# A change to a kernel

A Trainium2 kernel in raw Bass. Each change is traced through the code before it is run; then its result is given, and at the end why.

## The inputs

From the reference program:

~~~python
D_MODEL = 1024
BATCH = 1
SEQ = 512
DEPTH = 1
N_META = 16
D_MIX = 2 * D_MODEL
D_SSD = D_MIX // 2
SSD_HEAD_DIM = 64
SSD_HEADS = D_SSD // SSD_HEAD_DIM
SSD_GROUPS = 2
SSD_HEADS_PER_GROUP = SSD_HEADS // SSD_GROUPS
SSD_STATE = 128
SSD_CONV = 4
SSD_CHUNK = 256
D_XBC = D_SSD + 2 * SSD_GROUPS * SSD_STATE
D_S5 = D_MIX - D_SSD
S5_GROUP_WIDTH = 16
S5_GROUPS = D_S5 // S5_GROUP_WIDTH
S5_STATE = 64
D_FF = 4 * D_MODEL
D_IN_PROJ = D_SSD + D_XBC + SSD_HEADS + D_S5
NORM_EPS = 1e-5
DT_MIN = 0.001
DT_MAX = 0.1
_first_inputs = first_inputs
_narrow_inputs = first_inputs
DEPTH_2 = 2
CTX_LEN = 256
GRID_W = 64
CONV_DIM = 512
CONV_K = 31
NA_HEADS = 8
HEAD_DIM = 64
NA_DIM = NA_HEADS * HEAD_DIM
NA_KH_MAX = 8
NA_KW = 16
ROPE_THETA = 10000.0
FFN_DIM = 2816
FFN_CONV_K = 3
N_BRANCH = 2
EPS = 1e-6
GLU_END = 2 * CONV_DIM
QKV_END = GLU_END + 3 * NA_DIM
IN_DIM = QKV_END + N_BRANCH * D_MODEL
_drawn_inputs = setup_inputs
def setup_inputs(seed=0):
    out = dict(first_inputs(seed))
    for name, value in second_inputs(seed + 1).items():
        if name != "x":
            out[name + "_2"] = value
    return out
def setup_inputs(seed=0):
    import zlib
    import numpy as np
    out = dict(_drawn_inputs(seed))
    spreads = {}
    factors = {'lam_re': 6.675,
     'ctx_2': 2.748,
     'norm1_g_2': 8.0,
     'conv_dw_b_2': 8.0,
     'conv_ln_g_2': 8.0,
     'conv_ln_b_2': 8.0,
     'na_rpb_2': 8.0,
     'norm2_g_2': 6.392,
     'ffn_dw_b_2': 6.896,
     'final_norm_g_2': 2.837}
    for name, (base, spread) in spreads.items():
        noise = np.random.default_rng([zlib.crc32(name.encode()), seed]).standard_normal(out[name].shape)
        drawn = base * np.exp(spread * noise) if base else spread * noise
        out[name] = jnp.asarray(drawn.astype(out[name].dtype))
    for name, factor in factors.items():
        out[name] = (out[name] * factor).astype(out[name].dtype)
    return out
~~~

## The kernel

This version passes the check below. Parts that the changes do not touch are left out, as marked.

~~~python
import itertools
import math
import numpy as np
import concourse.bass as bass
import concourse.mybir as mybir
from concourse.alu_op_type import AluOpType as ALU
F32 = mybir.dt.float32
F32R = mybir.dt.float32r
ACT = mybir.ActivationFunctionType
AX = mybir.AxisListType
P = 128
DM = 1024
NT = DM // P
SEQ, N_META = 512, 16
TM = SEQ + N_META
HALF = TM // 2
SSD_HEADS, HEAD, STATE = 16, 64, 128
XBC_TILES = (DM + 4 * STATE) // P
CHUNK = 128
NCH = 5
FRONT = NCH * CHUNK - TM
S5_G, S5_H, S5_P = 64, 16, 64
LB = 8
NB = TM // LB
NB0 = N_META // LB
NPAIR = S5_G // 2
NBW = NB - 1
S5_KEPT = (2 * 16 + 2 * 9 + 2 * 8 + 1) * NPAIR
FF1 = 4 * DM
CTX = 256
CONV, KTAP = 512, 31
PADT = KTAP // 2
POOL_TAPS = 22
PHASES_DVE = 3
NH, DH = 8, 64
FF2_TILES = 22
CHUNKS2 = [(0, 8), (8, 8), (16, 6)]
GW, GH = 64, 8
NEG = -1e30
ROUND = 12582912.0
TWO_PI_HI, TWO_PI_LO = 6.28125, 2 * math.pi - 6.28125
R = 4
CREDIT = 4
U_U, U_DT, U_XBC, U_Z = 0, 8, 9, 21
U_OUT1, U_GLU, U_OUT2, U_FF = 29, 37, 53, 61
# ... lines 46 to 52 stand in the diff
N_LAYER = 20 + 24 + 8 + 16 + 8 + 16 + 8 + 12 + 8
N_WHOLE = 52
N_UNITS = N_B1 + N_WHOLE + 2 * N_LAYER + 8
WHOLE = (N_B1, N_B1 + N_WHOLE)
WIN_AT = [0, 1, 3, 4]
MIX = {2: (4, 0), 3: (5, 1)}
VEC = {}
def vec_layout():
    at = 0
    for name, n in ([("g_mix", 8), ("cw0", 12), ("cw1", 12), ("cw2", 12), ("cw3", 12), ("cb", 12),
                     ("dtb", 1), ("alog", 1), ("dskip", 8), ("g_ssd", 8), ("b_glu", 16), ("g_s5", 8),
                     ("g_mlp", 8), ("g_final", 8), ("gf2", 8), ("c", 16), ("eps5", 1), ("eps6", 1), ("halfpi", 1), ("one", 1)]
                    + [(f"{n}{l}", k) for l in range(2) for n, k in
                       (("bada", 48), ("n1", 8), ("n2", 8), ("dw", 4 * KTAP), ("dwb", 4), ("lng", 4), ("lnb", 4),
                        ("fw0", 44), ("fw1", 44), ("fw2", 44), ("fb", 44))]):
        VEC[name] = (at, n)
        at += n
    return at
NVEC = vec_layout()
CONST = {"ident": 0, "ones": 128, "ones512": 256, "tri": 384, "rot": 512, "cos": 640, "sin": 1152, "keep": 1664}
NCONST = 1664 + NCH * CHUNK
class Steps:
    def __init__(self, sem, names, first=0):
        self.sem, self.names, self.n = sem, names, len(names)
        self.first, self.taken = first, 0
    def part(self, passes):
        s = Steps(self.sem, self.names, self.taken)
        self.taken += passes
        return s
    def credit(self, eng):
        eng.nop().then_inc(self.sem, CREDIT * self.n)
    def past(self, step, i=0, back=0):
        return (i + (self.first + CREDIT - back)) * self.n + self.names.index(step) + 1
def build(nc, A, out, ud, yd, pd):
    base, K = 16640, 1024
    def at(name, shape, offset, dt=F32):
        assert base + offset + int(np.prod(shape[1:])) * 4 <= 229368, name
        return nc.alloc_sbuf_tensor_at(name, shape, dt, offset=base + offset, align_bytes=4)
    def sem(name):
        return nc.alloc_semaphore(name)
    def steps(name, *names):
        s = Steps(sem(name), names)
        every_steps.append(s)
# ... lines 96 to 176 left out
    def split_hi(act, g, i=0, rb=0):
        if g >= N_UNITS or whole(g):
            return
        s, rnd = slot(g, i, rb)
        act.wait_ge(landed[s], (raw_round(g, i, rb) + 1) * 16)
        act.wait_ge(unit_done[s], rnd + 1)
        act.activation(whi[:, s], wraw[:, s], ACT.Copy).then_inc(hi_done[s], 1)
# ... lines 184 to 194 left out
    def act_units(act, U, n, per=4):
        def body(i):
            for j in range(per):
                split_hi(act, U + j + R, i, per // R)
# ... lines 199 to 209 left out
    def pe_unit(pe, g, i, rb, xh, xl, T, nk=8, dual=False, wide=False, c0=0, more=None, half=None):
# ... lines 211 to 213 left out
        def product(w, x, kt, start, stop):
# ... lines 215 to 217 left out
            if more:
                last = second(pe, s, w, more[x is xl], kt, start, stop)
# ... lines 220 to 238 left out
    def pe_quad(pe, g, i, rb, xh, xl, T, nk=8, hi=None, lo=None, wide=False, c0=0, more=None, between=None, held=None, early=None):
        tail = nk - 2
        def product(j, w, x, kt, start=False, stop=False):
# ... lines 242 to 244 left out
            if more:
                last = second(pe, s, w, more[x is xl], kt, start, stop)
# ... lines 247 to 348 left out
    def norm_first_act(act):
        n = NORM["mix"]
        norm_root_act(act, n, TM, "eps5")
        for g in range(R - 1):
            split_hi(act, g)
        for kt in range(NT):
            norm_hi_act(act, n, kt, TM)
            if kt == 1:
                split_hi(act, R - 1)
# ... lines 358 to 503 left out
    def proj_act(act):
        for m in range(NT):
# ... lines 506 to 511 left out
            split_hi(act, U_U + m + R)
# ... lines 513 to 518 left out
        split_hi(act, U_DT + R)
# ... lines 520 to 527 left out
        for m in range(XBC_TILES):
# ... lines 529 to 534 left out
            split_hi(act, U_XBC + m + R)
# ... lines 536 to 538 left out
        for m in range(NT):
# ... lines 540 to 542 left out
            if m < R:
                split_hi(act, U_Z + m + R)
# ... lines 545 to 565 left out
            o = cac[:, j % 2]
            for k in range(3):
                ins = dve.scalar_tensor_tensor(o, cin[:, j % 2, k:k + TM], col(f"cw{k}", m), o, ALU.mult, ALU.add)
                if k < 2:
                    dve.drain()
            ins.then_inc(s_conv.sem, 1)
            dve.drain()
        for c in range(PHASES_DVE):
            s5_phases(dve, c)
    s_cs = sem("silu_c")
    ar = at("ar", [P, 512], O_C + 4 * CONST["keep"])
    s_ar = sem("ada_rows_zeroed")
    f_c, f_r = steps("ada_turned", "cols"), steps("ada_scalar", "rows", "ada")
    def ada_pe(pe, first, last):
        for u in range(first, last):
            j = u % 16
            s, rnd = ada_slot(u)
            if j == 0 and u > ADA_SSD:
                pe.wait_ge(f_r.sem, f_r.past("rows", u // 16 - 1))
            pe.wait_ge(ada_landed[s], (rnd + 1) * 16)
            w = wada[:, s].rearrange("p (k a) m -> p k (a m)", k=2)
            for h in range(2):
                kt, part = divmod(2 * j + h, 4)
                ins = pe.matmul(ps[32 * part:32 * part + 2, 3, :], cs[:, kt], w[:, h], start=kt == 0, stop=kt == 7)
            ins.then_inc(ada_used, 1)
    def ada_rows(act, a):
        act.wait_ge(ada_used, 16 * a + 16)
        act.wait_ge(f_c.sem, f_c.past("cols", a, 1))
        for part in range(4):
            h = slice(32 * part, 32 * part + 2)
            ins = act.activation(ar[h], ps[h, 3, :], ACT.Copy)
        ins.then_inc(f_r.sem, 1)
    def turned_bank(a):
        return 3 if a < ADA_SSD // 16 else 0
    def ada_cols(act, a):
        act.wait_ge(f_c.sem, f_c.past("cols", a))
        cols = ps[:, turned_bank(a), 0:32].rearrange("p (j a c) -> p a j c", j=4, a=4)
        act.activation(mod[:, :].rearrange("p l m c -> p (l m c)")[:, 32 * a:32 * a + 32].rearrange("p (a j c) -> p a j c", a=4, j=4),
                       cols, ACT.Copy).then_inc(f_r.sem, 1)
    def ada_turn(pe, a):
        pe.wait_ge(f_r.sem, f_r.past("rows", a))
        pe.wait_ge(f_r.sem, f_r.past("ada", a, 1))
        pick = ident.rearrange("p (a b) -> p a b", a=4)[:, :, 0:2]
# ... lines 609 to 615 stand in the diff
            b = colr(f"bada{l}", 48).unsqueeze(2).to_broadcast([P, 48, 2])
            dve.tensor_tensor(mod[:, l], mod[:, l], b, ALU.add)
        dve.drain()
        for l in range(2):
            for k, off in ((0, 8), (1, 32)):
                g = colr(f"n{k + 1}{l}", 8).unsqueeze(2).to_broadcast([P, 8, 2])
                dve.tensor_scalar(gm[:, l, k], mod[:, l, off:off + 8], 1.0, None, ALU.add)
                dve.drain()
                dve.tensor_tensor(gm[:, l, k], gm[:, l, k], g, ALU.mult)
        dve.drain()
    Y = at("Y", [P, NT, SEQ], O_HC)
    XS = O_HC + 16 * K
    xdt = at("xdt", [P, 16, HEAD], XS)
    xe = at("xe", [P, 16, HEAD], XS + 4096)
    btok = at("btok", [P, 2, STATE], XS + 8192)
    cbm = at("cbm", [P, 2, CHUNK], XS + 9216)
    st = at("st", [P, 2, 16, HEAD], XS + 10240)
    ce = at("ce", [P, 16, CHUNK], XS + 18432)
    eb = at("eb", [P, 16, CHUNK], XS + 26624)
    assert XS + 26624 == O_HH + K
    wd = at("wd", [P, 2, 16, CHUNK], O_H)
    d_pro, d_scal, d_exps = (steps("ssd_chunk_sums", "pro"), steps("ssd_scalars", "scal"), steps("ssd_decays", "exps"))
    d_xt, d_tb, d_bc, d_y, d_st = (steps("ssd_x_turned", "xt"), steps("ssd_b_turned", "tb"), steps("ssd_rows", "bc"),
                                   steps("ssd_y", "y"), steps("ssd_states", "st"))
    d_min, d_yv, d_xe, d_cb, d_wm, d_sv = (steps("ssd_clamped", "min"), steps("ssd_y_read", "yv"), steps("ssd_x_to_end", "xe"),
                                           steps("ssd_cb_masked", "cb"), steps("ssd_weights", "wm"), steps("ssd_state", "sv"))
    d_eb, d_w, d_bt, d_sd = (steps("ssd_growth", "eb"), steps("ssd_decayed", "w"), steps("ssd_b_kept", "bt"),
                             steps("ssd_state_decayed", "sd"))
    d_ce, d_gp, d_gd, d_sq = (steps("ssd_c_scaled", "ce"), steps("ssd_gated", "g"), steps("ssd_last_gated", "g"),
                              steps("ssd_squares", "sq"))
    d_ph, d_pp = sem("s5_phases_kept"), sem("s5_last_phases_kept")
    def chunk(c):
        return slice(c * CHUNK, (c + 1) * CHUNK)
    def heads_of(q):
        return slice(4 * q, 4 * q + 4)
    def group(g):
        return slice(8 * g, 8 * g + 8)
    def ssd_prologue_pe(pe):
        all_freed(pe, U_OUT1)
        pe.wait_ge(s_dtd.sem, s_dtd.past("dt"))
        for c in range(NCH):
            for k in range(2):
                pe.transpose(ps[:, 3, 64 + 32 * c + 16 * k:80 + 32 * c + 16 * k], ad[:, k, chunk(c)], ident[0:16, 0:16])
# ... lines 659 to 706 left out
    def ssd_pe(pe):
        ssd_prologue_pe(pe)
        ssd_turn_pe(pe, 0)
        for c in range(1, NCH):
            a = 16 * (c - 1)
            ada = lambda b, e: ada_pe(pe, a + b, a + e) if c < NCH - 1 else None
            ssd_rows_pe(pe, c, 0)
            ssd_rows_pe(pe, c, 1)
            if c > 1:
                ada_turn(pe, c - 2)
                ssd_y_pe(pe, c - 1, 0)
                pe.wait_ge(f_r.sem, f_r.past("ada", c - 2))
# ... lines 719 to 721 left out
            ada(0, 2)
            ssd_rows_pe(pe, c, 2)
            ada(2, 4)
# ... lines 725 to 727 left out
            ada(4, 8)
# ... lines 729 to 731 left out
            ada(8, 14)
            if c < NCH - 1:
                ssd_state_pe(pe, c)
            ada(14, 16)
# ... lines 736 to 764 left out
    def ssd_act(act):
# ... lines 766 to 769 left out
        for c in range(1, NCH):
            for g in range(2):
                ssd_grow_act(act, c, 2 * g)
                ssd_grow_act(act, c, 2 * g + 1)
                if c > 1 and g == 0:
                    ada_cols(act, c - 2)
# ... lines 776 to 779 left out
            if c < NCH - 1:
                ada_rows(act, c - 1)
            if c > 1:
                ssd_square_act(act, c - 1)
            if c == NCH - 1:
                act.wait_ge(ada_used, ADA_SSD)
                for g in range(U_OUT1, U_OUT1 + R):
                    split_hi(act, g)
# ... lines 788 to 890 left out
    def add_pe(pe, U, n, xh, xl, T, nk=8, hi=None, lo=None, more=None):
        pe_quad(pe, U, 0, 0, xh, xl, T, nk, hi=hi, lo=lo, more=more)
        loop(pe, n - 1, lambda i: [pe_unit(pe, U + R + j, i, 1, xh, xl, T, nk, more=more) for j in range(4)])
# ... lines 894 to 918 left out
    def add_norm_act(act, U, n, src, T):
        added = lambda e, kt: e.wait_ge(acc_free[(U + kt) % R], read_out(U + kt))
        root_ahead(act)
        for m in range(NT):
            split_hi(act, U + m + R)
# ... lines 924 to 975 left out
    f_tab, f_v, f_l = steps("s5_tables", "tab"), steps("s5_scan", "rot", "sp"), steps("s5_lo", "lo")
    f_hd, f_w, f_y = steps("s5_head", "bat", "k"), steps("s5_states", "w"), steps("s5_output", "y")
# ... lines 978 to 1081 left out
    def s5_load(sp, i):
        if i >= 3:
            sp.wait_ge(f_y.sem, f_y.past("y", i - 3))
        for k in range(LB):
            sp.dma_start(u3[i % 3][16 * k:16 * k + 16], ud[i].rearrange("(g h) (k c) -> k h g c", g=8, k=LB)[k]).then_inc(s_u3[i % 3], 16)
    def y_way(i):
        return 2 if i == NT - 1 else i % 2
    def s5_y_back(eng, i):
        eng.wait_ge(s_yw[y_way(i)], 128 * (1 if i == NT - 1 else i // 2 + 1))
        if i >= 2:
            eng.wait_ge(f_l.sem, f_l.past("lo", i - 2))
        eng.dma_start(yf[:, i % 2], yd[i % 2]).then_inc(s_yr[i], 16)
    def s5_tables(dve, i):
# ... lines 1095 to 1097 left out
                          d5[:, 8 * i:8 * i + 8].unsqueeze(2).to_broadcast([16, 8, 16]), ALU.mult)
        b = cab[:, i % 2]
        def product(o, n, x, w, neg):
            ta, tb, tc, td = (t[:, 0:4 * n * 16].rearrange("p (q k h) -> p q k h", q=4, k=n) for t in (t1, t2, t3, t4))
            xx = tuple(v.unsqueeze(2).to_broadcast([P, 4, n, 16]) for v in x)
            ww = tuple(v.rearrange("p k q -> p q k").unsqueeze(3).to_broadcast([P, 4, n, 16]) for v in w)
            dve.tensor_tensor(ta, xx[0], ww[0], ALU.mult)
            dve.tensor_tensor(tb, xx[1], ww[1], ALU.mult)
            dve.tensor_tensor(tc, xx[0], ww[1], ALU.mult)
            dve.tensor_tensor(td, xx[1], ww[0], ALU.mult)
            dve.drain()
            if neg:
                dve.wait_ge(f_y.sem, f_y.past("y", i, 2))
            dve.tensor_tensor(o[:, 0], ta, tb, ALU.subtract)
            if neg:
                ins = dve.scalar_tensor_tensor(o[:, 1].rearrange("p q k h -> p (q k h)"), tc.rearrange("p q k h -> p (q k h)"),
                                               -1.0, td.rearrange("p q k h -> p (q k h)"), ALU.mult, ALU.subtract)
            else:
                ins = dve.tensor_tensor(o[:, 1], tc, td, ALU.add)
            dve.drain()
            return ins
        product(ba, 8, (s5bar[:, 0, pr], s5bar[:, 1, pr]), (s5pwr[:, 0, :, pr], s5pwr[:, 1, :, pr]), False)
        product(b, 9, (cc5[:, 0, pr], cc5[:, 1, pr]), (s5pw[:, 0, :, pr], s5pw[:, 1, :, pr]), True).then_inc(f_tab.sem, 1)
    def s5_scan(dve, i):
        pr = slice(4 * i, 4 * i + 4)
        dve.wait_ge(f_w.sem, f_w.past("w", i))
        if i == 2 * PHASES_DVE:
            dve.wait_ge(d_pp, 1)
        n = 8 * NBW
        e = tuple(ej[:, r, pr].unsqueeze(1).to_broadcast([P, 2, 4, NBW]) for r in range(2))
        w = ps[:, 4:6, 0:4 * NBW].rearrange("p r (q c) -> p r q c", q=4)
        ta, tb = (t[:, 0:n].rearrange("p (r q c) -> p r q c", r=2, q=4) for t in (t1, t2))
        dve.tensor_tensor(ta, w, e[0], ALU.mult)
        dve.tensor_tensor(tb, w, e[1], ALU.mult).then_inc(f_v.sem, 1)
        dve.drain()
        dve.tensor_tensor(vv[:, 0], ta[:, 0], tb[:, 1], ALU.add)
        dve.tensor_tensor(vv[:, 1], ta[:, 1], tb[:, 0], ALU.subtract)
        dve.drain()
        dve.tensor_tensor_scan(sv[:, :].rearrange("p r q c -> p (r q c)"), dec[:, i % 2].rearrange("p r q c -> p (r q c)"),
                               vv[:, :].rearrange("p r q c -> p (r q c)"), 0.0, ALU.mult, ALU.add)
        dve.drain()
        ta, tb = (t[:, 0:8 * (NBW - 1)].rearrange("p (r q c) -> p r q c", r=2, q=4) for t in (t1, t2))
        e = tuple(ej[:, r, pr, 1:].unsqueeze(1).to_broadcast([P, 2, 4, NBW - 1]) for r in range(2))
# ... lines 1141 to 1146 stand in the diff
    def s5_lo(dve, i):
        dve.wait_ge(f_h.sem, f_h.past("hi", i))
        dve.tensor_tensor(hlo[:, i], yf[:, i % 2], hhi[:, i].bitcast(F32), ALU.subtract).then_inc(f_l.sem, 1)
    def s5_begin_dve(dve):
        dve.memset(dec[:, :, :, :, 0], 0.0)
        dve.memset(mt[:, :], 0.0).then_inc(s_m0, 1)
    def s5_dve(dve):
        for i in range(NT):
            s5_scan(dve, i)
            if i + 2 < NT:
                s5_tables(dve, i + 2)
            if i >= 2:
                s5_lo(dve, i - 2)
        s5_lo(dve, NT - 2)
# ... lines 1161 to 1167 stand in the diff
        last.then_inc(f_hd.sem, 1)
    def kernel_out(i, p, g):
        if g and i:
            return ps[0:16, 6 + p // 2, 256 + p % 2 * P:256 + (p % 2 + 1) * P]
        return ps[0:16, head_bank(i) + 2 + g, p * P:(p + 1) * P]
    def s5_k_pe(pe, i):
        pe.wait_ge(f_a.sem, f_a.past("kac", i, 1))
        if i >= 2:
            pe.wait_ge(f_g.sem, f_g.past("g", i - 2))
        def lags(p, r):
            for g in range(2):
                h = slice(64 * g, 64 * g + 64)
                last = pe.matmul(kernel_out(i, p, g), ba[h, r, p, LB - 1],
                                 cab[h, i % 2, r, p, 0:8].rearrange("p k h -> p (k h)"), start=r == 0, stop=r == 1)
            return last
        for p in range(4):
            lags(p, 0)
            for g in range(2):
                pe.matmul(kernel_out(i, p, g)[:, 0:16], ident[0:16, 0:16], dd[:, i % 2, 2 * p + g], start=False, stop=False)
            last = lags(p, 1)
        last.then_inc(f_hd.sem, 1)
    def s5_w_pe(pe, i):
        pe.wait_ge(f_a.sem, f_a.past("bat", i))
        pe.wait_ge(f_v.sem, f_v.past("rot", i, 1))
        pe.wait_ge(s_u3[i % 3], 128 * (i // 3 + 1))
        for p in range(4):
            for r in range(2):
                for g in range(2):
                    last = pe.matmul(ps[64 * g:64 * g + 64, 4 + r, p * NBW:(p + 1) * NBW],
                                     bat[:, r, p, 64 * g:64 * g + 64], u3[i % 3][:, 2 * p + g, 0:NBW], start=True, stop=True)
        last.then_inc(f_w.sem, 1)
    def s5_y_pe(pe, i, between):
        n = NBW - 1
        pe.wait_ge(f_v.sem, f_v.past("sp", i))
        pe.wait_ge(f_g.sem, f_g.past("g", i, 1))
        pe.wait_ge(f_a.sem, f_a.past("kac", min(i + 1, NT - 1)))
        for p in range(4):
            for r in range(2):
                for half in range(2):
                    for g in range(2):
                        h = slice(64 * g, 64 * g + 64)
                        pe.matmul(ps[64 * half:64 * half + 64, 6 + g, p * n:(p + 1) * n],
                                  cab[h, i % 2, r, p, 1 + 4 * half:5 + 4 * half].rearrange("p k h -> p (k h)"), spv[h, r, p],
                                  start=p == 0 and r == 0, stop=False)
        between()
        pe.wait_ge(f_d[i % 2], 128 * (i // 2 + 1))
        for p in range(4):
            for g in range(2):
                for half in range(2):
                    last = pe.matmul(ps[64 * half:64 * half + 64, 6 + g, p * n:(p + 1) * n],
                                     mt[:, i % 2, 2 * p + g, 64 * half:64 * half + 64], u3[i % 3][:, 2 * p + g, NB0:], start=False, stop=p == 3)
        last.then_inc(f_y.sem, 1)
    def s5_pe(pe):
        pe.wait_ge(s_m0, 1)
        s5_w_pe(pe, 0)
        all_freed(pe, U_GLU)
        s5_bat_pe(pe, 1)
        s5_k_pe(pe, 1)
        for i in range(NT):
# ... lines 1227 to 1238 stand in the diff
                s5_bat_pe(pe, i + 2)
                s5_k_pe(pe, i + 2)
            more(6, 8)
    def head_bank(i):
        return 0 if i else 4
    def s5_bat_act(act, i):
        b = head_bank(i)
        act.wait_ge(f_hd.sem, f_hd.past("bat", i))
        for r in range(2):
            act.activation(dec[:, i % 2, r, :, 1:], s5m8[:, 4 * i:4 * i + 4].unsqueeze(2).to_broadcast([P, 4, NBW - 1]), ACT.Copy)
        act.activation(bat[:, :], ps[:, b:b + 2].rearrange("p r (q m) -> p r q m", q=4), ACT.Copy).then_inc(f_a.sem, 1)
    def s5_kernel_act(act, i):
        b = head_bank(i)
        act.wait_ge(f_hd.sem, f_hd.past("k", i))
        if i >= 2:
            act.wait_ge(f_d[i % 2], 128 * (i // 2))
        k = ka[i % 2][:, :].rearrange("p (q g) k h -> p g q (k h)", g=2)
        if i:
            act.activation(k[:, 0], ps[0:16, b + 2].rearrange("p (q m) -> p q m", q=4), ACT.Copy)
            ins = act.activation(k[:, 1].rearrange("p (a q) m -> p a q m", a=2),
                                 ps[0:16, 6:8, 256:512].rearrange("p a (q m) -> p a q m", q=2), ACT.Copy)
        else:
            ins = act.activation(k, ps[0:16, b + 2:b + 4].rearrange("p g (q m) -> p g q m", q=4), ACT.Copy)
        ins.then_inc(f_a.sem, 1)
    def s5_move(act, i):
        act.wait_ge(f_a.sem, f_a.past("kac", i))
        for k in range(LB):
            act.dma_start(mt[16 * k:16 * k + 16, i % 2, :, 16 * k:],
                          ka[i % 2][:, :, 0:LB - k].rearrange("p g k h -> p g (k h)")).then_inc(f_d[i % 2], 16)
    def s5_hi(act, i):
        act.wait_ge(s_yr[i], 16)
        act.activation(hhi[:, i], yf[:, i % 2], ACT.Copy).then_inc(f_h.sem, 1)
    def s5_y_out(eng, i):
        eng.wait_ge(f_g.sem, f_g.past("g", i))
        if i >= 2:
            eng.wait_ge(s_yr[i - 2], 16)
        for k in range(LB):
            eng.dma_start(yd[i % 2].rearrange("(g h) (k c) -> k h g c", g=8, k=LB)[k], yk[16 * k:16 * k + 16, i % 2]).then_inc(s_yw[y_way(i)], 16)
    def s5_act(act):
        act.wait_ge(s_m0, 1)
        for i in range(2):
            s5_bat_act(act, i)
            s5_kernel_act(act, i)
            s5_move(act, i)
# ... lines 1283 to 1308 stand in the diff
    def glu_hi_pe(pe, kt):
        if kt == 1:
            pe.wait_ge(f_r.sem, f_r.past("ada", N_ADA // 16 - 1))
        pe.wait_ge(f_h.sem, f_h.past("hi", kt))
    def glu_act(act):
        act.wait_ge(f_l.sem, f_l.past("lo", NT - 1))
        n = NORM["s5"]
        out_done = lambda e, kt: e.wait_ge(acc_free[(U_GLU + 2 * kt) % R], read_out(U_GLU + 2 * kt))
        src = lambda kt: s5o[:, kt]
        for m in range(NT):
            g = U_GLU + 2 * m
            split_hi(act, g + R)
            s, rnd = slot(g + 1)
            act.wait_ge(unit_done[s], rnd + 2)
            act.wait_ge(acc_free[g % R], read_out(g, 0, 0, 1))
            act.activation(sgl[:, m % 2], ps[:, s, :], ACT.Sigmoid, bias=col("b_glu", m + 8)).then_inc(acc_free[s], 1)
            split_hi(act, g + 1 + R)
            if m:
                out_done(act, m - 1)
                raw_hi_act(act, n, m - 1, src, g1("g_s5"), xah)
                norm_square(act, n, m - 1, src, SEQ, out_done)
        out_done(act, NT - 1)
        raw_hi_act(act, n, NT - 1, src, g1("g_s5"), xah)
        norm_square(act, n, NT - 1, src, SEQ, out_done)
        norm_root_act(act, n, SEQ, "eps5")
    def glu_dve(dve):
        n, src = NORM["s5"], lambda kt: s5o[:, kt]
        for m in range(NT):
            g = U_GLU + 2 * m
            s, rnd = slot(g)
            dve.wait_ge(unit_done[s], rnd + 2)
            dve.wait_ge(acc_free[(g + 1) % R], read_out(g + 1))
            ins = dve.scalar_tensor_tensor(s5o[:, m].rearrange("p (c k) -> p k c", k=LB), ps[:, s, :].rearrange("p (k c) -> p k c", k=LB),
                                           col("b_glu", m), sgl[:, m % 2].rearrange("p (k c) -> p k c", k=LB), ALU.add, ALU.mult)
            ins.then_inc(acc_free[s], 1)
            if m:
                raw_lo_dve(dve, n, m - 1, src, g1("g_s5"), xah, xal)
                norm_add(dve, n, m - 1, SEQ)
        dve.drain()
        raw_lo_dve(dve, n, NT - 1, src, g1("g_s5"), xah, xal)
        norm_add(dve, n, NT - 1, SEQ)
        norm_rec_dve(dve, n, SEQ)
    def out2_act(act):
        n = NORM["mlp"]
        added = lambda e, kt: e.wait_ge(acc_free[(U_OUT2 + kt) % R], read_out(U_OUT2 + kt))
        for m in range(NT):
            split_hi(act, U_OUT2 + m + R)
# ... lines 1356 to 1410 left out
    def mlp_act(act, context):
        act.dma_start(resc[:, :], A["ctxT"]).then_inc(s_c, 16)
        first = NORM["c0a"]
        def chunk(c):
            for m in range(8):
# ... lines 1416 to 1418 left out
                split_hi(act, U_FF + m + R, c, 4)
# ... lines 1420 to 1423 left out
            if c is not LAST:
                for m in range(8):
                    split_hi(act, U_FF + 8 + m + R, c, 4)
# ... lines 1427 to 1429 left out
        for m in range(R):
            split_hi(act, N_B1 - 8 + m + R)
# ... lines 1432 to 1572 left out
    def kv_act(act, p, then):
# ... lines 1574 to 1576 left out
        for j in range(4):
# ... lines 1578 to 1582 left out
            split_hi(act, p.U + j + R)
        for j in range(4):
# ... lines 1585 to 1588 left out
            split_hi(act, g + R)
# ... lines 1590 to 1742 left out
    def evac_act(act, p, g):
# ... lines 1744 to 1763 left out
        split_hi(act, g + R)
# ... lines 1765 to 1792 left out
    def mix_act(act, p):
        T = p.T
        for m in range(4):
            g = p.U + 2 * m
            split_hi(act, g + R)
# ... lines 1798 to 1801 left out
            split_hi(act, g + 1 + R)
# ... lines 1803 to 1845 left out
    def post_dve(dve, p, i):
# ... lines 1847 to 1849 left out
        if k == 2:
            v = ps[:, 3, 0:p.T].rearrange("p (b d) -> p b d", d=P)
            if p.lat:
                dve.tensor_copy(vT[:, 0:2], v[:, 0:2])
                dve.tensor_copy(vT[:, 4:6], v[:, 2:4])
                for m_, (lo, hi) in MIX.items():
# ... lines 1856 to 1859 left out
        else:
# ... lines 1861 to 1867 left out
            else:
# ... lines 1869 to 1873 left out
                for m_, (lo, hi) in MIX.items():
# ... lines 1875 to 2091 left out
    def merge_act(act, p, then=None):
# ... lines 2093 to 2096 left out
        split_hi(act, p.U + 36 + R)
        for m in range(NT):
            if m + 1 < NT:
                split_hi(act, p.U + 37 + m + R)
# ... lines 2101 to 2130 left out
    def ffn_pe(pe, p, q):
        for U, D, t0, n in ffn_units(p):
            up = U if t0 else U + R
            more = (xchi, xclo) if q else None
# ... lines 2135 to 2139 left out
            loop(pe, (D - up) // R, lambda i: [pe_unit(pe, up + j, i, 1, xah, xal, p.T, more=more) for j in range(4)])
# ... lines 2141 to 2144 left out
            elif q:
                add_pe(pe, D, 2, h2hi, h2lo, p.T, n, more=(h2hi[:, :, SEQ:], h2lo[:, :, SEQ:]), **ready)
# ... lines 2147 to 2163 left out
    def last_down_pe(pe, D, nk, T, ready):
        c1 = passes[2]
        hi, lo = h2hi[:, :, SEQ:], h2lo[:, :, SEQ:]
        pe_quad(pe, D, 0, 0, h2hi, h2lo, T, nk, more=(hi, lo), **ready)
# ... lines 2168 to 2173 left out
    def last_down_act(act, D):
# ... lines 2175 to 2177 left out
        for j in range(R):
            split_hi(act, D + j + R)
# ... lines 2180 to 2186 left out
        split_hi(act, U_KV)
        norm_root_act(act, n, CTX, "eps6")
        for kt in range(NT):
            norm_hi_act(act, n, kt, CTX, c1.modv(0), (xkhi, xklo))
            if kt == 3:
                split_hi(act, U_KV + 1)
        split_hi(act, U_KV + 2)
        split_hi(act, U_KV + 3)
# ... lines 2195 to 2227 left out
    def out_latent_act(act, p, q):
# ... lines 2229 to 2231 left out
        for m in range(R):
            split_hi(act, p.U + 44 + m + R)
# ... lines 2234 to 2236 left out
        for m in range(NT):
            if m >= R:
                split_hi(act, p.U + 44 + m + R)
# ... lines 2240 to 2254 left out
    def ffn_act(act, p, q):
# ... lines 2256 to 2258 left out
        for U, D, t0, n in ffn_units(p):
# ... lines 2260 to 2262 left out
            for m in range(n):
                t, j = t0 + m, m % 2
                for k, name in enumerate("ag"):
# ... lines 2266 to 2275 left out
                    split_hi(act, g + R)
# ... lines 2277 to 2332 left out
    def out_context_act(act, p, then):
# ... lines 2334 to 2337 left out
        for m in range(R, NT):
            split_hi(act, p.U + 44 + m + R)
# ... lines 2340 to 2361 left out
    with nc.Block() as block:
        @block.sync
        def _(sp):
            sp.dma_start(pm[:, 0:3], A["s5_lam"]).then_inc(s_5in, 16)
            for h in range(4):
                sp.dma_start(xin[:, 2 * h:2 * h + 2], A["x0T"][:, 2 * h:2 * h + 2]).then_inc(s_in[h], 16)
            def load(g, row, i=0, rb=0):
                s = g % R
                if whole(g - R):
                    sp.wait_ge(unit_done[s], slot(g, i, rb)[1] + 1)
                elif g >= R:
                    sp.wait_ge(lo_done[s], freed_round(g, i, rb))
                sp.dma_start(wraw[:, s], A["stream"][row]).then_inc(landed[s], 16)
            def segment(g, row, n):
                loop(sp, n // R, lambda i: [load(g + j, i * R + (row + j), i, 1) for j in range(R)])
                for j in range(n - n % R, n):
                    load(g + j, row + j)
            sp.dma_start(vec[:, :], A["vecs"]).then_inc(s_cst, 16)
            for g in range(R):
                load(g, g)
            sp.dma_start(bin5[:, :], A["s5_bc"][:, 0:2]).then_inc(s_5b, 16)
            sp.dma_start(cst[:, 256:], A["consts"][:, 256:]).then_inc(s_more, 16)
            segment(R, R, U_OUT1 - R)
            sp.wait_ge(e_pv.sem, e_pv.past("kept"))
            sp.wait_ge(e_pa.sem, e_pa.past("mag"))
            sp.dma_start(pd, kept[:, :]).then_inc(s_kept, 16)
            segment(U_OUT1, U_OUT1, R)
            def unit_worked(sp, g):
                s, rnd = slot(g)
                sp.wait_ge(unit_done[s], rnd + 2)
            def load_ada(u):
                s, rnd = ada_slot(u)
                if u == ADA_SSD:
                    sp.wait_ge(ada_used, ADA_SSD)
                if u < RA:
                    unit_worked(sp, U_Z + R + (s - U_Z) % R)
                elif u < ADA_SSD or u >= ADA_SSD + RA:
                    sp.wait_ge(ada_used, u - RA + 1)
                else:
                    unit_worked(sp, U_OUT1 + R + (s - U_OUT1) % R)
                sp.dma_start(wada[:, s], A["w_ada"][u]).then_inc(ada_landed[s], 16)
            for u in range(ADA_SSD):
                load_ada(u)
            segment(U_OUT1 + R, U_OUT1 + R, R)
            sp.wait_ge(s_kept, 16)
            sp.wait_ge(n_lo.sem, n_lo.past("lo", 2 * NT - 1))
            sp.wait_ge(d_sq.sem, d_sq.past("sq", NCH - 2))
            sp.dma_start(ks[:, :], pd).then_inc(s_back, 16)
            sp.dma_start(cc5[:, :], A["s5_bc"][:, 2:4]).then_inc(s_5c, 16)
            sp.wait_ge(n_sum.sem, n_sum.past("sum", NORM["ssd"]))
            sp.dma_start(d5[:, :], A["s5_d"]).then_inc(s_5c, 16)
            for b in range(2):
                sp.wait_ge(s_uw[b], 16 * (NT // 2))
            for i in range(2):
                s5_load(sp, i)
            for i in range(NT):
                n = ADA_S5[i] if i + 1 < NT else 0
                for j in range(min(n, 4)):
                    load_ada(ADA_AT[i] + j)
                if i + 2 < NT:
# ... lines 2422 to 2429 stand in the diff
            segment(N_B1, N_B1, R)
            segment(N_B1 + R, N_B1 + R, N_WHOLE - R)
            segment(WHOLE[1], N_B1, R)
            segment(WHOLE[1] + R, N_B1 + R, N_LAYER - R)
            for j in range(8):
                load(U_KV + j, N_B1 + N_LAYER + 8 + 3 * (j % 4) + 1 + j // 4)
            segment(U_KV + 8, N_B1 + N_LAYER, N_LAYER)
            for kt in range(0, NT, 2):
                sp.wait_ge(n_fin.sem, n_fin.past("fin", NT + kt + 1))
                sp.dma_start(out[:, kt:kt + 2], res[:, kt:kt + 2]).then_inc(s_out, 16)
            sp.wait_ge(s_out, 16 * (NT // 2))
        @block.tensor
        def _(pe):
            pe.wait_ge(s_cst, 32)
            keep_busy(pe, 5, 4)
            norm_sums_pe(pe, NORM["mix"], TM)
            keep_busy(pe, 5, 1)
            norm_rows_pe(pe, NORM["mix"], TM)
            keep_busy(pe, 5, 3)
            proj_pe(pe)
            ssd_pe(pe)
            keep_busy(pe, 5, 4)
            raw_pe(pe, U_OUT1, "ssd", hhi, hlo, lambda: raw_sums_ssd(pe), lambda: s5_first_pe(pe))
            s5_pe(pe)
            add_pe(pe, U_GLU, 4, hhi, hlo, SEQ, hi=lambda pe, kt: glu_hi_pe(pe, kt),
                   lo=lambda pe, kt: pe.wait_ge(f_l.sem, f_l.past("lo", kt)))
            raw_pe(pe, U_OUT2, "s5", xah, xal, lambda: norm_sums_pe(pe, NORM["s5"], SEQ))
            keep_busy(pe, 5, 4)
            mlp_pe(pe)
            for p in passes:
                if p.key == "c1":
                    kv_pe(pe, p, passes[3])
                    continue
                mix_pe(pe, p)
                merge_pe(pe, p)
                if p.one:
                    pe_quad(pe, p.U + 44, 0, 0, m1, mlo, p.T, hi=lambda pe, kt: pe.wait_ge(p.m_w.sem, p.m_w.past("w", kt)))
                    norm_rows_pe(pe, passes[1].norm(0), SEQ)
                    for j in range(R):
                        pe_unit(pe, p.U + 48 + j, 0, 0, m1, mlo, p.T)
                elif p.l == 0:
                    out_latent_pe(pe, p, passes[0])
                    ffn_pe(pe, p, passes[0])
# ... lines 2473 to 2535 left out
            dve.wait_ge(s_5c, 32)
            s5_tables(dve, 0)
            for m in range(R, NT - 1):
                add_unit_dve(dve, U_OUT1 + m, 0, 0, m, res, SEQ, r=r)
            dve.drain()
            s5_tables(dve, 1)
            add_unit_dve(dve, U_OUT1 + NT - 1, 0, 0, NT - 1, res, SEQ, r=r)
            dve.drain()
            s5_dve(dve)
            ada_dve(dve)
            glu_dve(dve)
            out2_dve(dve)
            mlp_dve(dve, passes[0])
            for p in passes:
                if p.key == "c1":
                    kv_dve(dve, p, passes[3])
                    continue
                mix_dve(dve, p)
                merge_dve(dve, p, passes[1])
                if p.one:
                    out_context_dve(dve, p, passes[1])
                elif p.l == 0:
                    out_latent_dve(dve, p, passes[0])
                    ffn_dve(dve, p, passes[0])
                else:
                    add_norm_dve(dve, p.U + 44, p.norm(1), p.res, p.T, gate=p.modv(2))
                    norm_all("dve", p, 1)(dve)
                    ffn_dve(dve, p, None)
            norm_dve(dve, NORM["final2"], rsrc, SEQ, g1("gf2"), split=False)
        @block.gpsimd
        def _(pool):
            early = [e_pa, e_pv, n_acc, n_sq, n_sum]
            for s in early + [s for s in every_steps if s not in early]:
                s.credit(pool)
            for s in range(R):
                pool.nop().then_inc(unit_done[s], 1)
                pool.nop().then_inc(acc_free[s], 1)
            for g in range(R):
                split_lo(pool, g)
            pool_units(pool, U_U, 2)
            split_lo(pool, U_DT + R)
            pool_units(pool, U_XBC, 4)
            ssd_pool(pool)
# ... lines 2579 to 2585 stand in the diff
            for p in passes:
                if p.key == "c1":
                    pool_units(pool, p.U, 2)
                else:
                    mix_pool(pool, p)
                    if p.one:
                        for j in range(R):
                            split_lo(pool, WHOLE[1] + j)
                    else:
                        pool_units(pool, p.U + 36, 20 if p is passes[-1] else 21)
def consts():
    c = np.zeros((P, NCONST), np.float32)
    i = np.arange(P)
    c[:, CONST["ident"]:][:, :P] = np.eye(P)
    c[:, CONST["ones"]:][:, :P] = 1 / DM
    c[:, CONST["ones512"]:][:, :P] = 1 / CONV
    c[:, CONST["tri"]:][:, :P] = i[:, None] <= i[None, :]
    r = np.zeros((P, P))
    for m in range(P):
        if m % 32 < 16:
            r[m + 16, m] = -1
        else:
            r[m - 16, m] = 1
    c[:, CONST["rot"]:][:, :P] = r
    half = DH // 2
    inv = (np.float32(10000.0) ** (-np.arange(0, half, 2, dtype=np.float32) / half)).astype(np.float32)
    t = np.arange(SEQ)
    pos = np.where((i % DH < half)[:, None], (t // GW)[None], (t % GW)[None]).astype(np.float32)
    ang = (pos * inv[i % 16][:, None]).astype(np.float32)
    c[:, CONST["cos"]:][:, :SEQ] = np.cos(ang)
    c[:, CONST["sin"]:][:, :SEQ] = np.sin(ang)
    c[0:16, CONST["keep"]:] = np.arange(NCH * CHUNK) % CHUNK != 0
    return c
def tiles(w):
    k, m = w.shape
    return w.reshape(k // P, P, m // P, P).transpose(2, 1, 0, 3)
def rows_of_512(w):
    n, k, m = w.shape
    w = w.reshape(n, k // P, P, m // 2048, 4, 512).transpose(0, 3, 1, 4, 2, 5)
    return w.reshape(-1, 2, P, 512).transpose(0, 2, 1, 3).reshape(-1, P, 8, P)
def unit_stream(a):
    units = []
    def add(w):
# ... lines 2629 to 2709 left out
def window_bias(rpb):
    tile0 = [np.arange(16 * t, 16 * t + 16) for t in range(4)]
    stored = [tile0[0], tile0[1], None, None, tile0[2], tile0[3]]
    for m, (lo, hi) in MIX.items():
# ... lines 2714 to 2726 left out
def arrays_of(a):
    a = {k: np.asarray(v) for k, v in a.items()}
# ... lines 2729 to 2739 left out
    return {k: np.ascontiguousarray(v) for k, v in out.items()}
def kernel(**inputs):
# ... lines 2742 to 2745 left out
    A = {k: nc.dram_tensor(k, v.shape, F32, kind="ExternalInput").ap() for k, v in arrays.items()}
# ... lines 2747 to 2754 left out
~~~

## The check

Each version is built for the chip and then run in the instruction-level simulator with its race detector on. The run must end, and the outputs must be finite and agree with the reference within bounds. A version can fail by a data race, a semaphore race, a deadlock, NaN or inf, wrong values, a read of memory that it has not written, or a refusal by the build. The simulator fills memory that was never written with NaN and refuses most reads of bytes that still belong to an earlier tile.

## Change 1, to the kernel above

~~~diff
--- before.py
+++ after.py
@@ -46,7 +46,7 @@
 N_B1 = U_FF + 4 * 16
 N_ADA = 2 * 48
 ADA_SSD = 48
-ADA_S5 = [8, 8, 8, 8, 8, 8, 0]
+ADA_S5 = [6, 8, 8, 8, 8, 8, 2]
 ADA_AT = [ADA_SSD + sum(ADA_S5[:i]) for i in range(8)]
 assert ADA_AT[7] == N_ADA
 RA = 8
@@ -609,7 +609,7 @@
         for j in range(4):
             ins = pe.matmul(ps[:, turned_bank(a), 8 * j:8 * j + 8], ar[:, j * P:(j + 1) * P], pick, start=True, stop=True)
         ins.then_inc(f_c.sem, 1)
-    ADA_END = {1: 3, 3: 4, 5: 5}
+    ADA_END = {2: 3, 4: 4, 6: 5}
     def ada_dve(dve):
         dve.wait_ge(f_r.sem, f_r.past("ada", N_ADA // 16 - 1))
         for l in range(2):
@@ -1141,6 +1141,8 @@
         dve.tensor_tensor(ta, sv[:, :, :, 1:], e[0], ALU.mult)
         dve.tensor_tensor(tb, sv[:, :, :, 1:], e[1], ALU.mult)
         dve.drain()
+        if i == NT - 1:
+            dve.wait_ge(f_y.sem, f_y.past("y", i - 1))
         dve.tensor_tensor(spv[:, 0], ta[:, 0], tb[:, 1], ALU.subtract)
         dve.tensor_tensor(spv[:, 1], tb[:, 0], ta[:, 1], ALU.add).then_inc(f_v.sem, 1)
         dve.drain()
@@ -1161,7 +1163,7 @@
         s5_lo(dve, NT - 1)
     def s5_bat_pe(pe, i):
         pe.wait_ge(f_tab.sem, f_tab.past("tab", i))
-        pe.wait_ge(f_r.sem, f_r.past("ada", max([a for k, a in ADA_END.items() if k <= i - 3], default=2)))
+        pe.wait_ge(f_r.sem, f_r.past("ada", max([a for k, a in ADA_END.items() if k <= i - 2], default=2)))
         for r in range(2):
             for p in range(4):
                 last = pe.transpose(ps[:, head_bank(i) + r, p * P:(p + 1) * P], ba[:, r, p].rearrange("p k h -> p (k h)"), ident)
@@ -1227,12 +1229,14 @@
             def more(b, e):
                 if i + 1 < NT:
                     ada_pe(pe, min(ADA_AT[i] + b, ADA_AT[i + 1]), min(ADA_AT[i] + e, ADA_AT[i + 1]))
-            if i - 1 in ADA_END:
+            more(0, 2)
+            if i == NT - 2:
+                s5_w_pe(pe, i + 1)
+            s5_y_pe(pe, i, lambda: more(2, 4))
+            if i in ADA_END:
                 pe.wait_ge(f_a.sem, f_a.past("bat", i + 1))
-                ada_turn(pe, ADA_END[i - 1])
-            more(0, 2)
-            s5_y_pe(pe, i, lambda: more(2, 4))
-            if i + 1 < NT:
+                ada_turn(pe, ADA_END[i])
+            if i < NT - 2:
                 s5_w_pe(pe, i + 1)
             more(4, 6)
             if i + 2 < NT:
@@ -1283,26 +1287,26 @@
         for i in range(NT):
             if i == NT - 1:
                 split_hi(act, U_GLU + 2)
-            if i - 1 in ADA_END:
-                ada_cols(act, ADA_END[i - 1])
+            if i in ADA_END:
+                ada_rows(act, ADA_END[i])
+            if i == NT - 2:
+                for g in range(U_GLU, U_GLU + 2):
+                    split_hi(act, g)
             act.wait_ge(f_y.sem, f_y.past("y", i))
             if i >= 2:
                 act.wait_ge(s_yw[i % 2], 128 * (i // 2))
             act.activation(yk[:, i % 2].rearrange("p (q g) c -> p g q c", g=2),
                            ps[:, 6:8, 0:4 * (NBW - 1)].rearrange("p g (q c) -> p g q c", q=4), ACT.Gelu).then_inc(f_g.sem, 1)
+            if i in ADA_END:
+                ada_cols(act, ADA_END[i])
             if i + 2 < NT:
                 s5_bat_act(act, i + 2)
                 s5_kernel_act(act, i + 2)
-                if i in ADA_END:
-                    ada_rows(act, ADA_END[i])
                 s5_move(act, i + 2)
             elif i == NT - 1:
                 split_hi(act, U_GLU + R - 1)
             if i:
                 s5_hi(act, i - 1)
-            if i == NT - 2:
-                for g in range(U_GLU, U_GLU + 2):
-                    split_hi(act, g)
         s5_hi(act, NT - 1)
     sgl = at("sgl", [P, 2, SEQ], SA + 16 * K)
     s5o = at("s5o", [P, NT, SEQ], SA)
@@ -2422,8 +2426,9 @@
                     s5_load(sp, i + 2)
                 for j in range(4, n):
                     load_ada(ADA_AT[i] + j)
-                if i == NT - 3:
+                if i == NT - 2:
                     segment(U_GLU, U_GLU, R)
+            s5_y_back(sp, NT - 2)
             s5_y_out(sp, NT - 1)
             s5_y_back(sp, NT - 1)
             segment(U_GLU + R, U_GLU + R, N_B1 - U_GLU - R)
@@ -2579,7 +2584,8 @@
             pool_units(pool, U_OUT1, 1)
             for i in range(NT - 1):
                 s5_y_out(pool, i)
-                s5_y_back(pool, i)
+                if i < NT - 2:
+                    s5_y_back(pool, i)
             for g in range(U_GLU, U_GLU + R):
                 split_lo(pool, g)
             pool_units(pool, U_GLU, (N_B1 - U_GLU) // R - 1)
~~~

### Trace

1. Hunks in order.
 - `ADA_S5` becomes [6,8,8,8,8,8,2].
 - `ADA_END` becomes {2:3, 4:4, 6:5}.
 - `s5_scan` gains a `y` wait before `spv` when i=7.
 - `s5_bat_pe` looks back i-2 in place of i-3 (bank 0).
 - `s5_pe`: `ada_turn` moves after `s5_y_pe`, and `s5_w_pe(7)` moves before `s5_y_pe(6)` (banks 4, 5).
 - `s5_act`: `ada_rows` goes to the top, `ada_cols` after the Gelu, and the splits of `U_GLU`, `U_GLU+1` go before the Gelu at i=6.
 - SP: `segment(U_GLU...)` moves to i=6, and SP takes `s5_y_back(6)`.
 - Pool drops `s5_y_back(6)`.

2. Counts. The sum of `ADA_S5` is 48. `ADA_AT` = 48, 54, 62, 70, 78, 86, 94, 96, so the assert holds. Group 3 is units 48..63; at i=2 `more(0, 2)` issues 62, 63. Group 4 ends with 78, 79 at i=4. Group 5 ends with 94, 95 at i=6. Each group closes in `more(0, 2)` of an `ADA_END` trip. At i=6 `more(2,4)`, `more(4,6)` and `more(6,8)` clip to empty ranges.

3. Is bank 3 overwritten before `ada_rows` reads it? Unit 64 falls in `more(2, 4)` of i=2, inside `s5_y_pe(2)`. It has j=0 and waits `f_r.past("rows", 3)`. ACT issues `ada_rows(3)` at the top of i=2, after `ada_used` >= 64, and does not need `y` 2 for it. ACT trip 1 needs `k` 3, which PE issued in trip 1, and `s_yr[0]`. So there is no cycle. Unit 80 at i=4 repeats this with rows 4 and `ada_used` >= 80.

4. Does `ar` survive? `ada_rows(a)` waits `f_c.past("cols", a, 1)`, thus the turn of a-1 has finished. The `f_r` order on ACT is rows3, ada3, rows4, ada4, rows5, ada5, alternating as `Steps` assumes.

5. Bank 0 in trip 2: `ada_turn(3)` waits `f_a.past("bat", 3)`, whose ACT read of bank 0 belongs to ACT trip 1. Then `s5_bat_pe(4)` writes bank 0 after waiting ada with k <= 2, giving a=3. ACT runs `ada_cols(3)` after the Gelu of `y` 2, which PE has issued already, and before `s5_bat_act(4)`. No loop of waits. `s5_bat_pe(5)` asks k <= 3, again 3; `s5_bat_pe(6)` asks 4; `s5_bat_pe(7)` asks k <= 5, giving 4. All are met by ACT in earlier or the same trips.

6. Last turn: could GLU products overwrite bank 0 before `ada_cols(5)`? ACT now signals g(6) before `ada_cols(5)`, so `s5_y_pe(7)` no longer implies that read, and `hi_done` of `U_GLU` also precedes it. `glu_hi_pe` waits for ada only at kt=1. The kt=0 products therefore matter. `U_GLU`=37, and s = g % R gives banks 1, 2, 3 for 37, 38, 39, and bank 0 for unit 40. Unit 40 is `U_GLU + R - 1`; its `split_hi` stands in ACT trip 7 after Gelu(7), later than `ada_cols(5)`. Its high-part products need `hi_done[0]`; the PE wait itself is in lines left out. ACT is strict FIFO, so bank 0 is read first.

7. Banks 1, 2, 3 under GLU: bank 1 was last read by `s5_bat_act(7)` and bank 2 by `s5_kernel_act(7)`, both ACT trip 5. Bank 3 was read by `ada_rows(5)` at the top of trip 6, before the split of 39 in trip 7. Each precedes the corresponding split.

8. Do the earlier splits overwrite ada weights still in use? The `unit_worked` waits in `load_ada` suggest that `wada` shares bytes with the split weights; its allocation is left out. `ada_rows(5)` waits `ada_used` >= 96 and stands before the two splits, so all ada weights have been consumed. Pool's `split_lo(37)` follows `s5_y_out(6)`, which waits g(6), later still.

9. Can those splits starve? They wait `landed`. SP trip 6 loads 94 and 95, waiting `ada_used` 87 and 88, met in PE trip 5, then runs the segment. Its loads wait `lo_done` from OUT1 units, finished earlier. SP trip 5 waits `y` 4 at most and `ada_used` 86. PE reaches units 94, 95 without anything from ACT trip 6. This closes.

10. First ada loads: 48..53 in trip 0, 54..61 in trip 1. Units 48..55 use the `unit_worked` branch; 56 waits `ada_used` 49, met by PE trip 0. A middle trip: unit 73 waits 66, met in PE trip 2 by unit 65 in `more(2, 4)`.

11. `s5_w_pe(7)` before `s5_y_pe(6)`. It reads `bat`, waiting `bat` 7 (ACT trip 5); it reads u3[1], waiting 128*3, where the load waited only `y` 4. It writes banks 4, 5 after `rot` 6, so DVE has read them. The y products use banks 6, 7.
 The overwrite danger is `spv`: DVE scan 7 can now begin before `y` 6. The added `f_y.past("y", i - 1)` stands before both `spv` writes. PE's `y` 6 needs `sp` 6, g 5 and `kac` 7, none behind DVE's scan 7. `vv`, `sv`, `t1` and `t2` belong to DVE here.
 `dec[:, 1]` for 7 was written before `bat` 7 was signalled.

12. `s5_y_back(6)` on SP: it waits `s_yw[0]` >= 512, from outputs 0, 2, 4, 6, and `lo` 4. Pool had waited 384 before issuing output 6, so increments of 4 and 6 do not mix. `lo` 4 comes in DVE trip 6 after `hi` 4. The DMA fills `yf[:, 0]` and raises `s_yr[6]`; ACT's `s5_hi(6)` is in trip 7 after g(7), and SP reaches y_back(6) without needing g(7). Then `s5_y_out(7)` waits `s_yr[5]`, raised through pool, before writing yd[1]. `s5_y_back(7)` waits `s_yw[2]` 128 and `lo` 5. No cycle.

13. Pool now goes from output 6 straight to `split_lo`. For 39 and 40 it can need ACT trip 7, which waits `y` 7 and `s_yw[1]` >= 384, neither behind pool's splits. `ada_dve` follows `s5_dve` and waits ada 5, which ACT issues in trip 6 with only `cols` 5 as a condition.

14. Operands and shapes are unchanged, with no new allocation. The riskiest access is the `ada_cols(5)` read of bank 0, now after g(6). It is closed by `split_hi(act, U_GLU + R - 1)` coming later on ACT. The second is `spv`, closed by the new DVE wait. No fault was found, so the forecast is a pass, with the left-out waits of `pe_quad` as the remaining doubt.

Verdict before the run: it passes the check (chance of passing: 86 in 100).

### Result

The version passed the check. It also gave the right result on a Trainium2 chip.

## Why change 1 passed

A near version failed with a data race:

~~~text
RaceCondition: Single-core race (core 0)
WRITE(spv_114) without proper synchronization with prior op READ(spv_114) which is PE instruction #2609, but this WRITE is only synchronized with PE instructions through #2606.
Prior Instruction I-3336 :  PE Matmult out=[dt.float32@ps_set+265216:[[4096, 64], [1, 64]]] in=[dt.float32@spv_114_set:[[512, 64], [1, 64]], dt.float32@cab_109_set+80:[[2304, 64], [1, 64]]] start_tensor_calc=True stop_tensor_calc=False tile_size=(64, 64) tile_position=(0, 64) 
[cut]
~~~

From that version to this one:

~~~diff
--- before.py
+++ after.py
@@ -1142,4 +1142,6 @@
         dve.tensor_tensor(tb, sv[:, :, :, 1:], e[1], ALU.mult)
         dve.drain()
+        if i == NT - 1:
+            dve.wait_ge(f_y.sem, f_y.past("y", i - 1))
         dve.tensor_tensor(spv[:, 0], ta[:, 0], tb[:, 1], ALU.subtract)
         dve.tensor_tensor(spv[:, 1], tb[:, 0], ta[:, 1], ALU.add).then_inc(f_v.sem, 1)
~~~

The easiest place to break is `spv`, a single buffer that PE reads in `s5_y_pe` and DVE rewrites in the next `s5_scan`. For trips before NT - 2, `s5_w_pe(pe, i + 1)` follows `s5_y_pe(pe, i, ...)` on PE. The scan's `dve.wait_ge(f_w.sem, f_w.past("w", i))` therefore also covers the previous y reads, as it did in every trip of the passing kernel.

At i = 6 this change issues `s5_w_pe` for 7 first, so `w` 7 no longer says anything about `y` 6. The new `dve.wait_ge(f_y.sem, f_y.past("y", i - 1))` stands before both `spv` writes and restores the order. It makes no cycle, because `y` 6 needs `sp` 6, g 5, `kac` 7 and the f_d moves, and nothing that it needs is behind DVE's scan 7.

The near version lacks just that wait. Its message names a read with `cab` offset 80 (way 0, entry 5, an even i), output in bank 6, start True and tile position (0, 64). By the code's order that is the third matmul of a y step. PE #2606, the last one covered, is then likely the last matmul of `s5_w_pe` for 7. The rule that a wait must cover the last reader comes from the message. That completion of `w` covers earlier matmuls follows the Trainium skill's tensor engine page: matmuls complete in program order.

The trace in hindsight. The forecast was right. Step 11 decided it: it saw that scan 7 can begin before `y` 6 and closed this with the added wait.

Step 13 has one false phrase: `ada_cols(5)` "with only `cols` 5 as a condition". It stands behind the Gelu of trip 6 on ACT, so `y` 6 and `s_yw[0]` at 384 come first; neither depends on `ada_dve`, so the conclusion stands.

Step 6 rested partly on waits left out of `pe_quad`, and step 8 on a guessed sharing of `wada` bytes. The simulator pass settles that no race or deadlock shows there in this program; it does not confirm the guess. The chip run gave the right result.

To carry over. When one PE step is moved ahead of another, check each single buffer whose rewrite was ordered only through the moved step's semaphore. It then needs a wait that covers the last reader, such as one on the reader's own step, placed before the first write.
